# A change to a kernel

A Trainium2 kernel in Tile. Each change is traced through the code before it is run; then its result is given, and at the end why.

## The inputs

From the reference program:

~~~python
D_MODEL = 2048
BATCH = 1
SEQ = 256
DEPTH = 1
CHUNK = 64
SB_HEADS = 8
SB_HEAD_DIM = 128
SB_WIDTH = SB_HEADS * SB_HEAD_DIM
Q_BLOCK = 128
SGU_GROUPS = 8
SGU_GROUP_DIM = 128
SGU_WIDTH = SGU_GROUPS * SGU_GROUP_DIM
SGU_BLOCK = 128
N_BRANCHES = 2
IN_COLS = 3 * SB_WIDTH + 2 * SGU_WIDTH + N_BRANCHES * D_MODEL
N_GROUPS = 4
EXPERTS_PER_GROUP = 8
N_EXPERTS = N_GROUPS * EXPERTS_PER_GROUP
TOP_K_INNER = 2
D_EXPERT = 512
EXPERT_BLOCK = 128
LN_EPS = 1e-5
DEEPNORM_ALPHA = (2.0 * DEPTH) ** 0.25
DEEPNORM_BETA = (8.0 * DEPTH) ** -0.25
kernel_name = "chunk_causal_hybrid_sb_sgu_hmoe_deepnorm"
_drawn_inputs = setup_inputs
def setup_inputs(seed: int = 0) -> dict:
    key = jax.random.key(seed)
    ks = jax.random.split(key, 24)
    f32 = jnp.float32
    d = D_MODEL
    def nrm(k, shape, scale):
        return jax.random.normal(k, shape, f32) * scale
    return {
        "x": nrm(ks[0], (BATCH, SEQ, d), 1.0),
        "c": nrm(ks[1], (BATCH, d), 1.0),
        "w_ada": nrm(ks[2], (DEPTH, d, 6 * d), d ** -0.5),
        "b_ada": nrm(ks[3], (DEPTH, 6 * d), 0.01),
        "w_in": nrm(ks[4], (DEPTH, d, IN_COLS), d ** -0.5),
        "sgu_w": nrm(ks[5], (DEPTH, SGU_GROUPS, SGU_BLOCK, SGU_BLOCK), 0.5 * SGU_BLOCK ** -0.5),
        "sgu_b": 1.0 + nrm(ks[6], (DEPTH, SGU_GROUPS, SGU_BLOCK), 0.02),
        "sgu_ln_g": 1.0 + nrm(ks[7], (DEPTH, SGU_WIDTH), 0.02),
        "sgu_ln_b": nrm(ks[8], (DEPTH, SGU_WIDTH), 0.02),
        "w_proj_a": nrm(ks[9], (DEPTH, SB_WIDTH, d), SB_WIDTH ** -0.5),
        "w_proj_b": nrm(ks[10], (DEPTH, SGU_WIDTH, d), SGU_WIDTH ** -0.5),
        "w_out": nrm(ks[11], (DEPTH, d, d), DEEPNORM_BETA * d ** -0.5),
        "ln1_g": 1.0 + nrm(ks[12], (DEPTH, d), 0.02),
        "ln1_b": nrm(ks[13], (DEPTH, d), 0.02),
        "w_group": nrm(ks[14], (DEPTH, d, N_GROUPS), d ** -0.5),
        "b_group": nrm(ks[15], (DEPTH, N_GROUPS), 0.01),
        "w_router": nrm(ks[16], (DEPTH, d, N_EXPERTS), d ** -0.5),
        "b_router": nrm(ks[17], (DEPTH, N_EXPERTS), 0.01),
        "w_gate": nrm(ks[18], (DEPTH, N_EXPERTS, d, D_EXPERT), d ** -0.5),
        "w_up": nrm(ks[19], (DEPTH, N_EXPERTS, d, D_EXPERT), d ** -0.5),
        "w_down": nrm(ks[20], (DEPTH, N_EXPERTS, D_EXPERT, d), DEEPNORM_BETA * D_EXPERT ** -0.5),
        "ln2_g": 1.0 + nrm(ks[21], (DEPTH, d), 0.02),
        "ln2_b": nrm(ks[22], (DEPTH, d), 0.02),
    }
def setup_inputs(seed=0):
    import zlib
    import numpy as np
    out = dict(_drawn_inputs(seed))
    spreads = {}
    factors = {'b_ada': 4.654,
     'sgu_b': 8.0,
     'sgu_ln_g': 36.078,
     'sgu_ln_b': 36.112,
     'b_group': 64.0,
     'b_router': 19.984,
     'ln2_g': 7.489,
     'ln2_b': 7.803}
    for name, (base, spread) in spreads.items():
        noise = np.random.default_rng([zlib.crc32(name.encode()), seed]).standard_normal(out[name].shape)
        drawn = base * np.exp(spread * noise) if base else spread * noise
        out[name] = __import__('jax').numpy.asarray(drawn.astype(out[name].dtype))
    for name, factor in factors.items():
        out[name] = (out[name] * factor).astype(out[name].dtype)
    return out
~~~

## The kernel

This version passes the check below. Parts that the changes do not touch are left out, as marked.

~~~python
import math
from contextlib import ExitStack
import concourse.bass as bass
import concourse.tile as tile
from concourse import mybir
from concourse._compat import with_exitstack
F32 = mybir.dt.float32
F32R = mybir.dt.float32r
I32 = mybir.dt.int32
AF = mybir.ActivationFunctionType
ALU = mybir.AluOpType
AX = mybir.AxisListType
D = 2048
KT = 16
NT = 2
T = 256
H = 8
G = 8
NE = 32
EPS = 1e-5
ALPHA = 2.0 ** 0.25
FAR = 1000.0
# ... lines 23 to 28 stand in the diff
                 w_gu, w_down, ln1_c, ln1_g, ln1_b, ln2_g, ln2_b, out):
    nc = tc.nc
    E = mybir.EngineType
    ctx.enter_context(tc.manual_schedule(engines={E.SP, E.Pool}))
    cp = ctx.enter_context(tc.tile_pool(name="consts", bufs=1))
    wk = ctx.enter_context(tc.tile_pool(name="work", bufs=1))
    ps = ctx.enter_context(tc.tile_pool(name="psum", bufs=1, space=bass.MemoryType.PSUM))
    V, S, P, TE = nc.vector, nc.scalar, nc.gpsimd, nc.tensor
    def m8(name, dt=F32):
        return wk.tile([128, D], dt, name=name, tag="m8", bufs=NM8)
    def w8(name, dt=F32):
        return wk.tile([128, D], dt, name=name, tag="w", bufs=NW)
    def k4(name, dt=F32):
        return wk.tile([128, 1024], dt, name=name, tag="k4", bufs=1)
# ... lines 43 to 49 stand in the diff
        return ps.tile([128, 512], F32, name=name, tag="pb", bufs=4)
    def blocks(t, n=4):
        return [t[:, 512 * i:512 * (i + 1)] for i in range(n)]
    def row_bcast(v):
        return bass.AP(tensor=v.tensor, offset=v.offset, ap=[[0, 128], [1, D]])
    ring = [cp.tile([128, D], F32, name=f"ring{i}") for i in range(NST)]
    at = [0]
    def chunk(src, cond=None):
        t = ring[at[0] % len(ring)]
        at[0] += 1
        if cond is None:
            nc.sync.dma_start(t, src)
        else:
            nc.sync.dma_start(t, src, cond=cond)
# ... lines 64 to 74 stand in the diff
    S.dma_start(brc, b_r)
    lnc = cp.tile([128, 2, G], F32, name="lnc")
    S.dma_start(lnc, sgu_ln)
    wr = cp.tile([128, KT, 36], F32, name="wr")
# ... lines 79 to 89 stand in the diff
    before = cp.tile([128, 128], F32, name="before")
    P.affine_select(before, ones, [[1, 128]], ALU.is_gt, 0.0, base=0, channel_multiplier=-1)
    notbefore = cp.tile([128, 128], F32, name="notbefore")
    V.tensor_scalar(notbefore, before, -1.0, 1.0, op0=ALU.mult, op1=ALU.add)
    ident = cp.tile([128, 128], F32, name="ident")
# ... lines 95 to 102 stand in the diff
    V.memset(slotc, -1.0)
    for r in range(4):
        P.iota(slotc[32 * r:32 * r + 32, 0:1], pattern=[[0, 1]], base=0, channel_multiplier=1,
               allow_small_or_imprecise_dtypes=True)
    for h in range(2):
        P.iota(slotc[64 * h:64 * h + 64, 1 + h:9:2], pattern=[[64, 4]], base=32, channel_multiplier=1,
               allow_small_or_imprecise_dtypes=True)
# ... lines 110 to 113 left out
    def stats(parts, name):
        st = wk.tile([128, 4, 6], F32, name=f"st_{name}", tag="st", bufs=4)
        for i, p in enumerate(parts):
            V.bn_stats(st[:, i], p)
        return moments(st, len(parts), name)
    def moments(st, n, name):
        mv = wk.tile([128, 4], F32, name=f"mv_{name}", tag="mv", bufs=4)
        V.bn_aggr(mv[:, 0:2], st[:, :n])
        S.activation(mv[:, 3:4], mv[:, 1:2], AF.Sqrt, bias=eps)
# ... lines 123 to 138 stand in the diff
        V.tensor_sub(wl, w, wh)
        return wh, wl
    def split_out(dh, dl, src):
        S.copy(dh, src)
        V.tensor_sub(dl, src, dh)
    def mm3(acc, lh, ll, rh, rl, first, last):
        TE.matmul(acc, lh, rh, start=first, stop=False)
        TE.matmul(acc, lh, rl, start=False, stop=False)
        TE.matmul(acc, ll, rh, start=False, stop=last)
    big = wk.tile([128, KT * SLOTS], F32R, name="hT", tag="big", bufs=1)
    hh, hl = big[:, :2 * D], big[:, 2 * D:4 * D]
    def hT(part, kt, c0=0, c1=256):
        return part[:, kt * 256 + c0:kt * 256 + c1]
    w_at = [0]
    def in_chunk():
# ... lines 154 to 167 stand in the diff
        for kt in range(KT):
            s = slice(kt * 128, (kt + 1) * 128)
            mm3(acc, wh[:, s], wl[:, s], hT(hh, kt), hT(hl, kt), kt == 0, kt == KT - 1)
        return acc
    cols = {n: cp.tile([128, KT], F32, name=n) for n in ("sh1", "sc1", "sh2", "sc2")}
    def ada_quarter(v, s, dst):
        pg = pb(f"pg{v}")
        for c in range(4):
            w = chunk(w_ada1[v, s, c])
# ... lines 177 to 182 stand in the diff
        for b in range(4):
            TE.transpose(pc[:, b * 128:(b + 1) * 128], comp[:, b * 128:(b + 1) * 128], ident)
# ... lines 185 to 201 stand in the diff
            comp = k2(f"comp{v}")
            for h in range(2):
                acc = k4(f"acc{v}")
# ... lines 205 to 228 left out
            else:
# ... lines 230 to 232 left out
                dst = cols["sh2" if v == 3 else "sc2"]
                V.tensor_tensor(dst.rearrange("p (j b) -> p b j", b=4),
                                pc.rearrange("p (b j r) -> p b j r", b=4, j=4)[:, :, :, 0],
                                bcol[:, v * KT:(v + 1) * KT].rearrange("p (j b) -> p b j", b=4), op=ALU.add)
            yield
    ada_it = ada_steps()
# ... lines 239 to 244 stand in the diff
        TE.matmul(prs, ones, sgu[:, i * 512:(i + 1) * 512], start=True, stop=True)
        for g in range(4 * i, 4 * i + 4):
            V.scalar_tensor_tensor(bsg[:, g], prs[:, (g - 4 * i) * 128:(g - 4 * i + 1) * 128], lnc[:, 1, g:g + 1],
# ... lines 248 to 250 left out
    for n in range(NT):
        for g in range(2):
            S.activation(svv[:, n, g * 512:(g + 1) * 512], sva[g][n], AF.Gelu)
# ... lines 254 to 275 stand in the diff
        m = k1("mix")
# ... lines 277 to 283 stand in the diff
    def head(h, qk):
        q, k = qk[:, :256], qk[:, 256:]
        scr = m8("scr")
# ... lines 287 to 291 left out
        S.activation(r[0], r[0], AF.Exp, scale=-1.0)
        S.activation(r[0], r[0], AF.Ln, bias=1.0)
        V.scalar_tensor_tensor(r[1], z, 0.0, r[0], op0=ALU.max, op1=ALU.add)
# ... lines 295 to 318 left out
    mh = [m8(f"mh{i}", F32R) for i in range(2)]
    ml = [m8(f"ml{i}", F32R) for i in range(2)]
    def mT(part, kt, c0=0, c1=256):
        return part[kt // 8][:, (kt % 8) * 256 + c0:(kt % 8) * 256 + c1]
    for i in range(KT):
# ... lines 324 to 328 left out
        wh, wl = split(chunk(w_pr[i]))
        for b, (oh, ol, sg) in enumerate(((oah, oal, sa), (obh, obl, sb))):
            acc = pa(f"pr{i}{b}")[:, :256]
            for k in range(8):
                s = slice((b * 8 + k) * 128, (b * 8 + k + 1) * 128)
                t = slice(k * 256, (k + 1) * 256)
                mm3(acc, wh[:, s], wl[:, s], oh[:, t], ol[:, t], k == 0, k == 7)
# ... lines 336 to 343 stand in the diff
        TE.matmul(pr0[:36, 0:1], wr[:, kt], cols["sh2"][:, kt:kt + 1], start=kt == 0, stop=kt == KT - 1)
    V.tensor_add(c4[:, 3:4], pr0[:36, 0:1], brc)
    V.tensor_mul(wr, wr, cols["sc2"][:, :, None].to_broadcast([128, KT, 36]))
    pr1 = pb("pr1")
    for kt in range(KT):
# ... lines 349 to 351 left out
    rowc = cp.tile([128, 4, 36], F32, name="rowc")
    prc = pb("prc")
# ... lines 354 to 364 stand in the diff
        TE.matmul(pe, ident[32 * j:32 * j + 32, 32 * j:32 * j + 1].to_broadcast([32, 128]),
                  gate1[0][32 * j:32 * j + 32, :], start=True, stop=True)
# ... lines 367 to 437 stand in the diff
        m = rt([NT, 1], name + "m")
        V.tensor_reduce(m, vals, axis=AX.X, op=ALU.max)
        oh = rt([NT, w], name + "o")
        V.tensor_tensor(oh, vals, m.to_broadcast([128, NT, w]), op=ALU.is_equal)
        V.tensor_mul(oh, oh, desc[:, None, :w].to_broadcast([128, NT, w]))
        f = rt([NT, 1], name + "f")
        V.tensor_reduce(f, oh, axis=AX.X, op=ALU.max)
        V.tensor_tensor(oh, oh, f.to_broadcast([128, NT, w]), op=ALU.is_equal)
        return m, oh
# ... lines 447 to 453 stand in the diff
    m1, o1 = first_max(ig, 8, "e1")
    ig2 = rt([NT, 8], "ig2")
    V.scalar_tensor_tensor(ig2, o1, -1e30, ig, op0=ALU.mult, op1=ALU.add)
    m2, o2 = first_max(ig2, 8, "e2")
    ee = rt([2, NT, NE], "ee")
# ... lines 459 to 461 left out
    eh = rt([NT, NE], "eh")
    V.tensor_add(eh, ee[:, 0], ee[:, 1])
    pk = pb("pk")
    TE.matmul(pk[:, 64:96], ones, eh[:, 0], start=True, stop=False)
    TE.matmul(pk[:, 64:96], ones, eh[:, 1], start=False, stop=True)
# ... lines 467 to 472 stand in the diff
    V.tensor_copy(cs[0][:, 32:], pk[:, 64:96])
    for i in range(5):
        a, b = cs[i % 2], cs[1 - i % 2]
        V.tensor_add(b[:, 32:], a[:, 32:], a[:, 32 - (1 << i):64 - (1 << i)])
    first = rt([NE], "first")
    V.tensor_sub(first, cs[1][:, 32:], pk[:, 64:96])
# ... lines 479 to 485 stand in the diff
    V.tensor_reduce(p2, pp, axis=AX.X, op=ALU.add)
    ioslot = k2("ioslot")
    P.iota(ioslot, pattern=[[1, 512]], base=0, channel_multiplier=0, allow_small_or_imprecise_dtypes=True)
# ... lines 489 to 494 left out
    cnt = cp.tile([128, 2 * NE + 1], I32, name="cnt")
    V.tensor_copy(cnt[:, :NE], pk[:, 64:96])
# ... lines 497 to 512 stand in the diff
            TE.matmul(pg, nh[n][:, s], hot[:, n * 512:(n + 1) * 512], start=n == 0, stop=False)
            TE.matmul(pg, nl[n][:, s], hot[:, n * 512:(n + 1) * 512], start=False, stop=n == NT - 1)
        if kt % 2:
            V.tensor_scalar(xs[:, kt, :512], pg, cols["sc2"][:, kt:kt + 1], cols["sh2"][:, kt:kt + 1], op0=ALU.mult,
                            op1=ALU.add)
# ... lines 518 to 568 stand in the diff
    def add_rows(sl, y, done=None):
        for n in range(NT):
            for j in range(4):
                po = pb("po")
                TE.matmul(po, sl(j)[:, n * 128:(n + 1) * 128], y(j), start=True, stop=True)
                s = xa[n][:, 512 * j:512 * (j + 1)]
# ... lines 575 to 587 stand in the diff
                if narrow:
                    for j in range(4):
                        TE.matmul(pn[32 * j:32 * j + 32, :256].rearrange("p (a f) -> p a f", a=2), narrow[0][:, kt],
                                  w[:, k, :, 128 * j:128 * (j + 1)], start=st, stop=sp)
                if wide:
                    for j in range(2):
# ... lines 594 to 600 stand in the diff
            for i in range(w // 128):
                TE.transpose(pt[:, i * 128:(i + 1) * 128], hb[:, i * 128:(i + 1) * 128], ident)
# ... lines 603 to 620 left out
        if narrow:
            el = narrow[1]
            for n in range(4):
                V.tensor_mul(y4[32 * el:32 * el + 32, 512 * n:512 * (n + 1)], pdn[32 * n:32 * n + 32, :],
                             gate2[0][32 * n:32 * n + 32, :])
# ... lines 626 to 636 stand in the diff
        lhs = ident[:32, c0:c1]
        if rep == 128:
            lhs = lhs.to_broadcast([32, 128])
        else:
            t = k1("selt")[:32, :128]
            V.tensor_copy(t.rearrange("p (e s) -> p e s", s=rep), lhs[:, :, None].to_broadcast([32, c1 - c0, rep]))
# ... lines 643 to 667 stand in the diff
                V.tensor_copy(xw, xs[:, :, bass.ds(f + 32, 64)])
# ... lines 669 to 710 stand in the diff
    def a(name):
        return np.asarray(i[name])
    w = a("w_in")[0]
    def turned(c0, n):
        return w[:, c0:c0 + n * 128].reshape(16, 128, n, 128).transpose(2, 1, 0, 3).reshape(n, 128, 2048)
# ... lines 716 to 723 stand in the diff
    w_r = np.concatenate([a("w_group")[0], a("w_router")[0]], 1).reshape(16, 128, 36).transpose(1, 0, 2)
    gu = np.stack([a("w_gate")[0], a("w_up")[0]], 2)
    gu = gu.reshape(32, 8, 2, 128, 2, 512).transpose(0, 1, 3, 2, 4, 5).reshape(32, 8, 128, 2048)
# ... lines 727 to 732 left out
        sgu_wt=a("sgu_w")[0].transpose(2, 0, 1), sgu_b=a("sgu_b")[0],
# ... lines 734 to 737 left out
        ln1_g=a("ln1_g")[0], ln1_b=a("ln1_b")[0], ln2_g=a("ln2_g")[0], ln2_b=a("ln2_b")[0])
    return {n: np.ascontiguousarray(v) for n, v in arrays.items()}
def kernel(**inputs):
# ... lines 741 to 744 left out
    args = [nc.dram_tensor(n, v.shape, mybir.dt.from_np(v.dtype), kind="ExternalInput").ap()
            for n, v in arrays.items()]
    args.append(nc.dram_tensor("out_0", (256, 2048), F32, kind="ExternalOutput").ap())
# ... lines 748 to 751 left out
~~~

## The check

Each version is built for the chip and then run in the instruction-level simulator with its race detector on. The run must end, and the outputs must be finite and agree with the reference within bounds. A version can fail by a data race, a semaphore race, a deadlock, NaN or inf, wrong values, a read of memory that it has not written, or a refusal by the build. The simulator fills memory that was never written with NaN and refuses most reads of bytes that still belong to an earlier tile. Tile gives a tile its slot at its first write; tiles of one tag take their slots in the order in which the code first writes them, while other ready work may be reordered; a deadlock over slots is found when the kernel is built.

## Change 1, to the kernel above

~~~diff
--- before.py
+++ after.py
@@ -23,6 +23,8 @@
 NST = 4
 NW = 6
 NM8 = 8
+A_PACE = (2, 2, 2, 2, 0, 0)
+A_LAST = (1, 1, 1, 1, 1, 1)
 SLOTS = 512 + 64
 @with_exitstack
 def trunk_kernel(ctx, tc, x, c_t, w_ada1, w_ada2, b_ada, b_adac, w_in, sgu_wt, sgu_b, sgu_ln, w_pr, w_o, w_r, b_r,
@@ -43,7 +45,7 @@
     def k2(name, dt=F32):
         return wk.tile([128, 512], dt, name=name, tag="k2", bufs=4)
     def k1(name, dt=F32):
-        return wk.tile([128, 256], dt, name=name, tag="k1", bufs=4)
+        return wk.tile([128, 256], dt, name=name, tag="k1", bufs=5)
     def pa(name):
         return ps.tile([128, 512], F32, name=name, tag="pa", bufs=4)
     def pb(name):
@@ -64,11 +66,6 @@
         return t
     cact = cp.tile([128, KT], F32, name="cact")
     S.dma_start(cact, c_t)
-    X = []
-    for n in range(NT):
-        t = m8(f"x{n}")
-        nc.sync.dma_start(t, x[n * 128:(n + 1) * 128])
-        X.append(t)
     bcol = cp.tile([128, 6 * KT], F32, name="bcol")
     S.dma_start(bcol, b_adac)
     brc = cp.tile([36, 1], F32, name="brc")
@@ -79,11 +76,6 @@
     S.dma_start(wr, w_r)
     l1c = cp.tile([128, 3, KT], F32, name="l1c")
     S.dma_start(l1c[:, 0:2], ln1_c)
-    sgu = m8("sgu")
-    wst = sgu[:, :1024].rearrange("p (g t) -> p g t", g=G)
-    bsg = sgu[:, 1024:].rearrange("p (g t) -> p g t", g=G)
-    S.dma_start(wst, sgu_wt)
-    S.dma_start(bsg, bass.AP(tensor=sgu_b.tensor, offset=sgu_b.offset, ap=[[0, 128], [1, 1024]]))
     ones = cp.tile([128, 128], F32, name="ones")
     V.memset(ones, 1.0)
     V.memset(l1c[:, 2:3], 1.0)
@@ -95,8 +87,6 @@
     P.affine_select(ident, ones, [[1, 128]], ALU.is_equal, 0.0, base=0, channel_multiplier=-1)
     eps = cp.tile([128, 1], F32, name="eps")
     V.memset(eps, EPS)
-    iorow = cp.tile([128, 64], F32, name="iorow")
-    P.iota(iorow, pattern=[[1, 64]], base=0, channel_multiplier=0, allow_small_or_imprecise_dtypes=True)
     desc = cp.tile([128, 8], F32, name="desc")
     P.iota(desc, pattern=[[-1, 8]], base=8, channel_multiplier=0, allow_small_or_imprecise_dtypes=True)
     slotc = cp.tile([128, 9], F32, name="slotc")
@@ -123,16 +113,22 @@
         V.reciprocal(mv[:, 2:3], mv[:, 3:4])
         return mv
     nT = [m8(f"nT{i}") for i in range(2)]
-    for n in range(NT):
-        mv = stats(blocks(X[n]), f"x{n}")
-        V.tensor_scalar(X[n], X[n], mv[:, 0:1], mv[:, 2:3], op0=ALU.subtract, op1=ALU.mult)
-    for kp in range(8):
-        pt = pb(f"pt{kp}")
-        for k in range(2):
-            for n in range(NT):
-                TE.transpose(pt[:, k * 256 + n * 128:k * 256 + (n + 1) * 128],
-                             X[n][:, (2 * kp + k) * 128:(2 * kp + k + 1) * 128], ident)
-        S.copy(nT[kp // 4][:, (kp % 4) * 512:(kp % 4 + 1) * 512], pt)
+    def turn_x():
+        X = []
+        for n in range(NT):
+            t = m8(f"x{n}")
+            nc.sync.dma_start(t, x[n * 128:(n + 1) * 128])
+            X.append(t)
+        for n in range(NT):
+            mv = stats(blocks(X[n]), f"x{n}")
+            V.tensor_scalar(X[n], X[n], mv[:, 0:1], mv[:, 2:3], op0=ALU.subtract, op1=ALU.mult)
+        for kp in range(8):
+            pt = pb(f"pt{kp}")
+            for k in range(2):
+                for n in range(NT):
+                    TE.transpose(pt[:, k * 256 + n * 128:k * 256 + (n + 1) * 128],
+                                 X[n][:, (2 * kp + k) * 128:(2 * kp + k + 1) * 128], ident)
+            S.copy(nT[kp // 4][:, (kp % 4) * 512:(kp % 4 + 1) * 512], pt)
     def split(w):
         wh, wl = w8("wh", F32R), w8("wl", F32R)
         S.copy(wh, w)
@@ -154,14 +150,21 @@
         i = w_at[0]
         w_at[0] += 1
         return split(chunk(w_in[i]))
-    def row_quarter(accs, q):
-        wh, wl = in_chunk()
+    def row_quarter(accs, parts, q, first, last):
+        wh, wl = parts
         for k in range(4):
             kt = 4 * q + k
             s = slice(k * 512, (k + 1) * 512)
             for n in range(NT):
                 mm3(accs[n], hT(hh, kt, n * 128, n * 128 + 128), hT(hl, kt, n * 128, n * 128 + 128),
-                    wh[:, s], wl[:, s], kt == 0, kt == KT - 1)
+                    wh[:, s], wl[:, s], first and k == 0, last and k == 3)
+    def col_quarter(accs, parts, q):
+        wh, wl = parts
+        for t in range(4):
+            for k in range(4):
+                s = slice(k * 512 + t * 128, k * 512 + (t + 1) * 128)
+                mm3(accs[t // 2][:, (t % 2) * 256:(t % 2 + 1) * 256], wh[:, s], wl[:, s], hT(hh, 4 * q + k),
+                    hT(hl, 4 * q + k), k == 0, k == 3)
     def col_tile(name):
         wh, wl = in_chunk()
         acc = pa(name)[:, :256]
@@ -177,6 +180,8 @@
             for k in range(4):
                 TE.matmul(pg[32 * k:32 * k + 32, :], csg[:, 4 * c + k:4 * c + k + 1].to_broadcast([128, 32]),
                           w[:, 512 * k:512 * (k + 1)], start=c == 0, stop=c == 3)
+            if c < 3:
+                yield
         comp = k2(f"comp{v}")
         S.copy(comp, pg)
         pc = pb("pcols")
@@ -185,17 +190,40 @@
         V.tensor_reduce(dst[:, 4 * s:4 * s + 4], pc.rearrange("p (b j r) -> p b j r", b=4, j=4)[:, :, :, 0],
                         axis=AX.X, op=ALU.add)
         V.tensor_add(dst[:, 4 * s:4 * s + 4], dst[:, 4 * s:4 * s + 4], bcol[:, v * KT + 4 * s:v * KT + 4 * s + 4])
+        yield
+    def ada_stage(s):
+        yield from ada_quarter(0, s, cols["sh1"])
+        if s == 0:
+            turn_x()
+        yield from ada_quarter(1, s, cols["sc1"])
+    vt, sut = m8("vt"), m8("sut")
+    vtv = vt.rearrange("p (n c) -> p n c", n=NT)
     sva = [[pa(f"sv{g}{n}") for n in range(NT)] for g in range(2)]
-    va = [[pb(f"va{n}") for n in range(NT)]]
-    for s in range(4):
-        ada_quarter(0, s, cols["sh1"])
-        ada_quarter(1, s, cols["sc1"])
+    def park(dst, acc, first):
+        if first:
+            S.copy(dst, acc)
+        else:
+            V.tensor_add(dst, dst, acc)
+    def in_stage(s):
         for kt in range(4 * s, 4 * s + 4):
             t = nT[kt // 8][:, (kt % 8) * 256:(kt % 8 + 1) * 256]
             V.tensor_scalar(t, t, cols["sc1"][:, kt:kt + 1], cols["sh1"][:, kt:kt + 1], op0=ALU.mult, op1=ALU.add)
             split_out(hT(hh, kt), hT(hl, kt), t)
-        for accs in (sva[0], sva[1], va[0]):
-            row_quarter(accs, s)
+        for g in range(2):
+            row_quarter(sva[g], in_chunk(), s, s == 0, s == 3)
+            yield
+        for g in range(2):
+            accs = [pb(f"v{g}{n}") for n in range(NT)]
+            row_quarter(accs, in_chunk(), s, True, True)
+            for n in range(NT):
+                park(vtv[:, n, g * 512:(g + 1) * 512], accs[n], s == 0)
+            yield
+        for g in range(2):
+            accs = [pb(f"su{g}{n}") for n in range(2)]
+            col_quarter(accs, in_chunk(), s)
+            for n in range(2):
+                park(sut[:, (2 * g + n) * 512:(2 * g + n + 1) * 512], accs[n], s == 0)
+            yield
     gate1, gate2 = [None], [None]
     def ada_steps():
         for v in (2, 3, 4, 5):
@@ -239,6 +267,19 @@
     def ada_step(n=1):
         for _ in range(n):
             next(ada_it, None)
+    for _ in ada_stage(0):
+        pass
+    sgu = m8("sgu")
+    wst = sgu[:, :1024].rearrange("p (g t) -> p g t", g=G)
+    bsg = sgu[:, 1024:].rearrange("p (g t) -> p g t", g=G)
+    for s in range(4):
+        ahead = ada_stage(s + 1) if s < 3 else ada_it
+        for i, _ in enumerate(in_stage(s)):
+            for _ in range(A_PACE[i] if s < 3 else A_LAST[i]):
+                next(ahead, None)
+        if s == 2:
+            nc.sync.dma_start(wst, sgu_wt)
+            nc.sync.dma_start(bsg, bass.AP(tensor=sgu_b.tensor, offset=sgu_b.offset, ap=[[0, 128], [1, 1024]]))
     V.memset(wst[64:128, :, 0:64], 0.0)
     for i in range(2):
         prs = pb(f"prs{i}")
@@ -254,22 +295,10 @@
     for n in range(NT):
         mv = stats(blocks(svv[:, n], 2), f"sv{n}")
         V.tensor_scalar(svv[:, n], svv[:, n], mv[:, 0:1], mv[:, 2:3], op0=ALU.subtract, op1=ALU.mult)
-    vt = m8("vt")
-    vtv = vt.rearrange("p (n c) -> p n c", n=NT)
-    for n in range(NT):
-        S.copy(vtv[:, n, :512], va[0][n])
-    va.append([pa(f"vb{n}") for n in range(NT)])
-    for q in range(4):
-        row_quarter(va[1], q)
-        ada_step()
-    for n in range(NT):
-        S.copy(vtv[:, n, 512:], va[1][n])
+    for g in range(2):
+        S.activation(sut[:, g * 1024:(g + 1) * 1024], sut[:, g * 1024:(g + 1) * 1024], AF.Gelu)
     obh, obl = m8("obh", F32R), m8("obl", F32R)
     for g in range(G):
-        acc = col_tile(f"su{g}")
-        ada_step()
-        u = k1("u")
-        S.activation(u, acc, AF.Gelu)
         pm = pb("pm")[:, :256]
         for n in range(NT):
             TE.matmul(pm[:, n * 128:(n + 1) * 128], svv[:, n, g * 128:(g + 1) * 128], wst[:, g], start=True, stop=True)
@@ -277,7 +306,7 @@
         V.scalar_tensor_tensor(m.rearrange("p (n t) -> p n t", n=NT), pm.rearrange("p (n t) -> p n t", n=NT),
                                lnc[:, 0, g:g + 1], bsg[:, g:g + 1].to_broadcast([128, NT, 128]),
                                op0=ALU.mult, op1=ALU.add)
-        V.tensor_mul(m, m, u)
+        V.tensor_mul(m, m, sut[:, g * 256:(g + 1) * 256])
         split_out(obh[:, g * 256:(g + 1) * 256], obl[:, g * 256:(g + 1) * 256], m)
     oah, oal = m8("oah", F32R), m8("oal", F32R)
     qscale = 128.0 ** -0.5
@@ -336,8 +365,8 @@
             V.tensor_mul(sg, sg, acc)
         P.tensor_add(sa, sa, sb)
         split_out(mT(mh, i), mT(ml, i), sa)
-        ada_step()
-    ada_step(64)
+        if i % 2:
+            ada_step()
     c4 = cp.tile([36, 4], F32, name="c4")
     pr0 = pb("pr0")
     for kt in range(KT):
@@ -354,11 +383,13 @@
     for i in range(4):
         TE.transpose(prc[:, i * 64:i * 64 + 36], c4[:, i:i + 1].to_broadcast([36, 128]), ident[:36, :36])
     V.tensor_copy(rowc, prc[:, :256].rearrange("p (i e) -> p i e", i=4)[:, :, :36])
-    t_ = []
+    big = wk.tile([128, KT * SLOTS], F32, name="tl", tag="big", bufs=1)
+    t_ = [big[:, n * D:(n + 1) * D] for n in range(NT)]
+    l1g, l1b = big[:, 2 * D:3 * D], big[:, 3 * D:4 * D]
     for n in range(NT):
-        t = m8(f"xr{n}")
-        S.dma_start(t, x[n * 128:(n + 1) * 128])
-        t_.append(t)
+        S.dma_start(t_[n], x[n * 128:(n + 1) * 128])
+    S.dma_start(l1g, row_bcast(ln1_g))
+    S.dma_start(l1b, row_bcast(ln1_b))
     g1 = m8("g1")
     for j in range(4):
         pe = pb("pe")
@@ -367,71 +398,121 @@
         S.copy(g1[:, j * 512:(j + 1) * 512], pe)
     dummy = cp.tile([128, 1], F32, name="dummy")
     st1 = [wk.tile([128, 4, 6], F32, name=f"st_t{n}", tag="st", bufs=4) for n in range(NT)]
-    for g in range(4):
-        accs = [pa(f"y{g}{n}") for n in range(NT)]
-        for q in range(4):
-            wh, wl = split(chunk(w_o[g * 4 + q]))
-            for k in range(4):
-                kt = 4 * q + k
-                s = slice(k * 512, (k + 1) * 512)
-                for n in range(NT):
-                    mm3(accs[n], mT(mh, kt, n * 128, n * 128 + 128), mT(ml, kt, n * 128, n * 128 + 128),
-                        wh[:, s], wl[:, s], kt == 0, kt == KT - 1)
+    def residual(g, accs):
         s = slice(g * 512, (g + 1) * 512)
         for n in range(NT):
             y = k2("yt")
             V.tensor_mul(y, accs[n], g1[:, s])
             V.scalar_tensor_tensor(t_[n][:, s], t_[n][:, s], ALPHA, y, op0=ALU.mult, op1=ALU.add)
             V.bn_stats(st1[n][:, g], t_[n][:, s])
+    for g in range(4):
+        accs = [pa(f"y{g}{n}") for n in range(NT)]
+        for q in range(4):
+            wh, wl = split(chunk(w_o[g * 4 + q]))
+            for n in range(NT):
+                for k in range(4):
+                    kt = 4 * q + k
+                    s = slice(k * 512, (k + 1) * 512)
+                    mm3(accs[n], mT(mh, kt, n * 128, n * 128 + 128), mT(ml, kt, n * 128, n * 128 + 128),
+                        wh[:, s], wl[:, s], kt == 0, kt == KT - 1)
+            if q % 2:
+                ada_step()
         if g == 2:
             S.activation(dummy, eps, AF.Sqrt)
-    l1g, l1b = w8("l1g"), w8("l1b")
-    S.dma_start(l1g, row_bcast(ln1_g))
-    S.dma_start(l1b, row_bcast(ln1_b))
+            ada_step(64)
+        if g < 3:
+            residual(g, accs)
+    boundary = ExitStack()
+    boundary.enter_context(tc.manual_schedule(engines={E.PE, E.Activation, E.DVE}))
+    residual(3, accs)
     xa = [w8(f"xa{n}") for n in range(NT)]
+    nh = [m8(f"nh{n}", F32R) for n in range(NT)]
+    nl = [m8(f"nl{n}", F32R) for n in range(NT)]
     nst = at[0] % NST
     ring = ring[nst:] + ring[:nst]
-    ring += [w8(f"ringw{i}") for i in range(2)]
-    nh = [m8(f"nh{n}", F32R) for n in range(NT)]
-    nl = [m8(f"nl{n}", F32R) for n in range(NT)]
-    sc = []
-    for n in range(NT):
+    ring += [w8(f"ringw{i}") for i in range(4)] + [m8(f"ringm{i}") for i in range(4)]
+    at[0] = 0
+    sc = [None, None]
+    plT = pa("plT")[:36, :256]
+    tT = {}
+    def norm_a(n):
         mv = moments(st1[n], 4, f"t{n}")
         V.scalar_tensor_tensor(xa[n], t_[n], mv[:, 0:1], l1g, op0=ALU.subtract, op1=ALU.mult)
         c = wk.tile([128, 8], F32, name=f"sc{n}", tag=f"sc{n}")
         V.scalar_tensor_tensor(xa[n], xa[n], mv[:, 2:3], l1b, op0=ALU.mult, op1=ALU.add, accum_out=c[:, 0:1])
         V.tensor_scalar(c[:, 1:2], c[:, 0:1], -1.0 / D, None, op0=ALU.mult)
+        sc[n] = (mv, c)
+    def norm_b(n):
+        c = sc[n][1]
         S.activation(nh[n], xa[n], AF.Square, bias=c[:, 1:2], accum_out=c[:, 2:3])
         S.activation(c[:, 3:4], c[:, 2:3], AF.Sqrt, bias=eps, scale=1.0 / D)
+    def norm_c(n):
+        mv, c = sc[n]
         V.reciprocal(c[:, 4:5], c[:, 3:4])
         V.tensor_mul(c[:, 5:6], c[:, 1:2], c[:, 4:5])
         V.scalar_tensor_tensor(c[:, 6:7], mv[:, 0:1], -1.0, mv[:, 2:3], op0=ALU.mult, op1=ALU.mult)
-        sc.append((mv, c))
-    plT = pa("plT")[:36, :256]
-    for kp in range(8):
+    def high(n):
+        c = sc[n][1]
+        S.activation(nh[n], xa[n], AF.Identity, bias=c[:, 5:6], scale=c[:, 4:5])
+    def low(n):
+        c = sc[n][1]
+        V.tensor_scalar(t_[n], xa[n], c[:, 1:2], c[:, 4:5], op0=ALU.add, op1=ALU.mult)
+        P.tensor_sub(nl[n], t_[n], nh[n])
+    def turn(kp):
         pt = pb(f"ptr{kp}")
         for k in range(2):
             for n in range(NT):
                 TE.transpose(pt[:, k * 256 + n * 128:k * 256 + (n + 1) * 128],
                              t_[n][:, (2 * kp + k) * 128:(2 * kp + k + 1) * 128], ident)
-        t = k2("tT")
-        S.copy(t, pt)
+        tT[kp] = k2("tT")
+        S.copy(tT[kp], pt)
+    def route(kp):
         for k in range(2):
             kt = 2 * kp + k
-            TE.matmul(plT, wr[:, kt], t[:, k * 256:(k + 1) * 256], start=kt == 0, stop=kt == KT - 1)
+            TE.matmul(plT, wr[:, kt], tT[kp][:, k * 256:(k + 1) * 256], start=kt == 0, stop=kt == KT - 1)
+    norm_a(0)
+    turn(0)
+    turn(1)
+    route(0)
+    turn(2)
+    route(1)
+    norm_b(0)
+    norm_a(1)
+    turn(3)
+    route(2)
+    turn(4)
+    route(3)
+    norm_c(0)
+    high(0)
+    norm_b(1)
+    turn(5)
+    route(4)
+    turn(6)
+    route(5)
+    turn(7)
+    route(6)
+    route(7)
+    norm_c(1)
     lT = k1("lT")
     S.copy(lT[:36], plT)
     pl = pb("pl")
     for n in range(NT):
         TE.transpose(pl[:, n * 64:n * 64 + 36], lT[:36, n * 128:(n + 1) * 128], ident[:36, :36])
+    high(1)
+    low(0)
+    low(1)
     def rt(shape, name):
         return wk.tile([128] + shape, F32, name=name, tag=name)
     lg = rt([NT, 36], "lg")
-    tmp = rt([NT, 36], "tmp")
+    pp = rt([2, NT, NE], "pp")
+    rw = rt([2, NT, NE], "rw")
+    tmp = pp.rearrange("p a n e -> p (a n e)")[:, :NT * 36].rearrange("p (n e) -> p n e", n=NT)
     for n in range(NT):
         mv, c = sc[n]
         V.scalar_tensor_tensor(tmp[:, n], rowc[:, 1], c[:, 6:7], rowc[:, 0], op0=ALU.mult, op1=ALU.add)
         V.scalar_tensor_tensor(tmp[:, n], rowc[:, 2], c[:, 1:2], tmp[:, n], op0=ALU.mult, op1=ALU.add)
+    for n in range(NT):
+        mv, c = sc[n]
         V.scalar_tensor_tensor(lg[:, n], pl[:, n * 64:n * 64 + 36], mv[:, 2:3], tmp[:, n], op0=ALU.mult, op1=ALU.add)
         V.scalar_tensor_tensor(lg[:, n], lg[:, n], c[:, 4:5], rowc[:, 3], op0=ALU.mult, op1=ALU.add)
     def first_max(vals, w, name):
@@ -447,7 +528,7 @@
     gl = lg[:, :, 0:4]
     gm, go = first_max(gl, 4, "g")
     gob = go[:, :, :, None].to_broadcast([128, NT, 4, 8])
-    el = rt([NT, 4, 8], "el")
+    el = rw[:, 0].rearrange("p n (g e) -> p n g e", g=4)
     V.tensor_mul(el, lg[:, :, 4:36].rearrange("p n (g e) -> p n g e", g=4), gob)
     ig = rt([NT, 8], "ig")
     V.tensor_reduce(ig, el.rearrange("p n g e -> p n e g"), axis=AX.X, op=ALU.add)
@@ -467,6 +548,14 @@
     TE.matmul(pk[:, 0:32], before, eh[:, 0], start=True, stop=True)
     TE.matmul(pk[:, 32:64], before, eh[:, 1], start=True, stop=False)
     TE.matmul(pk[:, 32:64], ones, eh[:, 0], start=False, stop=True)
+    ge = rt([NT, 4], "ge")
+    V.tensor_tensor(ge, gl, gm.to_broadcast([128, NT, 4]), op=ALU.subtract)
+    S.activation(ge, ge, AF.Exp)
+    w2 = rt([NT, 1], "w2")
+    V.tensor_sub(w2, m2, m1)
+    S.activation(w2, w2, AF.Exp)
+    far = rt([NT, NE], "far")
+    V.tensor_scalar(far, eh, -FAR, FAR, op0=ALU.mult, op1=ALU.add)
     cs = [rt([64], f"cs{i}") for i in range(2)]
     for i in range(2):
         V.memset(cs[i][:, :32], 0.0)
@@ -479,7 +568,6 @@
     pos = rt([NT, NE], "pos")
     V.tensor_tensor(pos, pk[:, :64].rearrange("p (n e) -> p n e", n=NT), first[:, None, :].to_broadcast([128, NT, NE]),
                     op=ALU.add)
-    pp = rt([2, NT, NE], "pp")
     for k in range(2):
         V.tensor_mul(pp[:, k], ee[:, k], pos)
     p2 = rt([2, NT], "p2")
@@ -497,16 +585,11 @@
     V.tensor_copy(cnt[:, NE + 1:], first)
     mc = rt([1], "mc")
     V.tensor_reduce(mc, pk[:, 64:96], axis=AX.X, op=ALU.max)
+    V.scalar_tensor_tensor(mc, pk[:, 64:65], 64.0, mc, op0=ALU.add, op1=ALU.max)
     V.tensor_copy(cnt[:, NE:NE + 1], mc)
-    n2 = t_
-    for n in range(NT):
-        mv, c = sc[n]
-        S.activation(nh[n], xa[n], AF.Identity, bias=c[:, 5:6], scale=c[:, 4:5])
-        V.tensor_scalar(n2[n], xa[n], c[:, 1:2], c[:, 4:5], op0=ALU.add, op1=ALU.mult)
-        P.tensor_sub(nl[n], n2[n], nh[n])
     xs = wk.tile([128, KT, SLOTS], F32, name="xs", tag="big", bufs=1)
     P.memset(xs[:, :, 512:], 0.0)
-    for kt in range(KT):
+    def gather(kt):
         pg = pb("pgat")
         s = slice(kt * 128, (kt + 1) * 128)
         for n in range(NT):
@@ -518,51 +601,44 @@
         else:
             S.activation(xs[:, kt, :512], pg, AF.Identity, bias=cols["sh2"][:, kt:kt + 1],
                          scale=cols["sc2"][:, kt:kt + 1])
-    ge = rt([NT, 4], "ge")
-    V.tensor_tensor(ge, gl, gm.to_broadcast([128, NT, 4]), op=ALU.subtract)
-    S.activation(ge, ge, AF.Exp)
-    w2 = rt([NT, 1], "w2")
-    V.tensor_sub(w2, m2, m1)
-    S.activation(w2, w2, AF.Exp)
-    pg_ = rt([NT, 1], "pgrp")
-    V.tensor_reduce(pg_, ge, axis=AX.X, op=ALU.add)
-    V.reciprocal(pg_, pg_)
-    w1 = rt([NT, 1], "w1")
-    V.tensor_scalar(w1, w2, 1.0, None, op0=ALU.add)
-    V.reciprocal(w1, w1)
-    V.tensor_mul(w1, w1, pg_)
-    V.tensor_mul(w2, w2, w1)
-    rw = rt([2, NT, NE], "rw")
-    V.tensor_mul(pp[:, 0], ee[:, 0], w1.to_broadcast([128, NT, NE]))
-    V.tensor_mul(pp[:, 1], ee[:, 1], w2.to_broadcast([128, NT, NE]))
-    V.tensor_add(rw[:, 1], pp[:, 0], pp[:, 1])
-    V.tensor_scalar(eh, eh, -FAR, FAR, op0=ALU.mult, op1=ALU.add)
-    V.tensor_tensor(rw[:, 0], pk[:, :64].rearrange("p (n e) -> p n e", n=NT), eh, op=ALU.add)
     rwT = k2("rwT")
-    prt = pb("prt")
-    for a in range(2):
-        for n in range(NT):
-            TE.transpose(prt[:32, a * 256 + n * 128:a * 256 + (n + 1) * 128], rw[:, a, n], ident)
-    V.tensor_copy(rwT[:32], prt[:32, :])
-    ring += [w8(f"ringl{i}") for i in range(2)]
+    def weights():
+        pg_ = rt([NT, 1], "pgrp")
+        V.tensor_reduce(pg_, ge, axis=AX.X, op=ALU.add)
+        V.reciprocal(pg_, pg_)
+        w1 = rt([NT, 1], "w1")
+        V.tensor_scalar(w1, w2, 1.0, None, op0=ALU.add)
+        V.reciprocal(w1, w1)
+        V.tensor_mul(w1, w1, pg_)
+        V.tensor_mul(w2, w2, w1)
+        V.tensor_mul(pp[:, 0], ee[:, 0], w1.to_broadcast([128, NT, NE]))
+        V.tensor_mul(pp[:, 1], ee[:, 1], w2.to_broadcast([128, NT, NE]))
+        V.tensor_add(rw[:, 1], pp[:, 0], pp[:, 1])
+        V.tensor_tensor(rw[:, 0], pk[:, :64].rearrange("p (n e) -> p n e", n=NT), far, op=ALU.add)
+        prt = pb("prt")
+        for a in range(2):
+            for n in range(NT):
+                TE.transpose(prt[:32, a * 256 + n * 128:a * 256 + (n + 1) * 128], rw[:, a, n], ident)
+        V.tensor_copy(rwT[:32], prt[:32, :])
     misc, y4 = m8("misc"), m8("y4")
     g64 = misc[:, :1024].rearrange("p (b c) -> p b c", b=2)
     xnb = [misc[:, 1024 + 512 * i:1536 + 512 * i].rearrange("p (k s) -> p k s", k=KT) for i in range(2)]
-    for b in range(2):
-        pe = pb("pe2")
-        for h in range(2):
-            j = 2 * b + h
-            TE.matmul(pe[64 * h:64 * h + 64, :], ident[32 * j:32 * j + 32, 32 * j:32 * j + 1].to_broadcast([32, 64]),
-                      gate2[0][32 * j:32 * j + 32, :], start=True, stop=True)
-        S.copy(g64[:, b], pe)
+    ring += [m8(f"ringl{i}") for i in range(2)]
+    def gate2_halves():
+        for b in range(2):
+            pe = pb("pe2")
+            for h in range(2):
+                j = 2 * b + h
+                TE.matmul(pe[64 * h:64 * h + 64, :],
+                          ident[32 * j:32 * j + 32, 32 * j:32 * j + 1].to_broadcast([32, 64]),
+                          gate2[0][32 * j:32 * j + 32, :], start=True, stop=True)
+            S.copy(g64[:, b], pe)
     P.memset(y4, 0.0)
     for n in range(NT):
         P.tensor_scalar(xa[n], xa[n], ALPHA, None, op0=ALU.mult)
-    ring += [m8(f"ringm{i}") for i in range(6)]
-    at[0] = 0
     xw = k4("xw").rearrange("p (k s) -> p k s", k=KT)
-    def slot_rows(psl, col):
-        sl = k1("sl")
+    def slot_rows(psl, col, sl=None):
+        sl = k1("sl") if sl is None else sl
         V.tensor_scalar(sl, psl[:, :256], slotc[:, col:col + 1], None, op0=ALU.is_equal)
         V.tensor_mul(sl, sl, psl[:, 256:])
         return sl
@@ -575,13 +651,15 @@
                 V.tensor_add(s, s, po)
                 if done:
                     done(n, j, s)
-    def expert(gu, dn, narrow=None, wide=None):
+    def expert(gu, dn, narrow=None, wide=None, before_c=None, own=None):
         if wide:
             pw = pa("pguw")
         if narrow:
             pn = pa("pgun")
         for c in range(8):
             w = gu[c].rearrange("p (k a f) -> p k a f", k=2, a=2)
+            if before_c:
+                before_c(c)
             for k in range(2):
                 kt = 2 * c + k
                 st, sp = kt == 0, kt == KT - 1
@@ -594,7 +672,8 @@
                         TE.matmul(pw[64 * j:64 * j + 64, :].rearrange("p (a f) -> p a f", a=2), xw[:, kt],
                                   w[:, k, :, 256 * j:256 * (j + 1)], start=st, stop=sp)
         def act(p, w):
-            sg, hb, hbT = k1("sg"), k1("hb"), k1("hbT")
+            sg, hb, hbT = [own[0][:, 256 * i:256 * (i + 1)] for i in range(3)] if own else \
+                (k1("sg"), k1("hb"), k1("hbT"))
             S.activation(sg[:, :w], p[:, :w], AF.Silu)
             V.tensor_mul(hb[:, :w], sg[:, :w], p[:, w:2 * w])
             pt = pa("ptr")
@@ -626,11 +705,11 @@
         if wide:
             ys = []
             for b in range(2):
-                y = k2("yw")
+                y = own[1][:, 512 * b:512 * (b + 1)] if own else k2("yw")
                 V.tensor_mul(y, pdw[b], g64[:, b])
                 ys.append(y)
             psl = wide[0]()
-            sl = [slot_rows(psl, wide[1] + h) for h in range(2)]
+            sl = [slot_rows(psl, wide[1] + h, own and own[0][:, 1024 + 256 * h:1280 + 256 * h]) for h in range(2)]
             add_rows(lambda j: sl[j % 2], lambda j: ys[j // 2])
     def sel_rows(c0, c1, rep):
         psl = pb("psl")
@@ -643,25 +722,73 @@
             lhs = t
         TE.matmul(psl, lhs, rwT[:32], start=True, stop=True)
         return psl
-    l2 = []
-    st2 = [wk.tile([128, 4, 6], F32, name=f"st_o{n}", tag="st", bufs=4) for n in range(NT)]
-    for q in range(NE // 4):
-        for el in range(4):
-            e = 4 * q + el
-            if e == NE - 2:
+    def sources(e):
+        return [w_gu[e, c] for c in range(8)] + [w_down[e, j * 128:(j + 1) * 128] for j in range(4)]
+    def load(e, cond=None, new=0):
+        t = [chunk(a, cond if c >= new else None) for c, a in enumerate(sources(e))]
+        return t[:8], t[8:]
+    def some(e):
+        return nc.sync.value_load(cnt[:1, e:e + 1], min_val=0, max_val=T) > 0
+    def rows0(c):
+        if c == 0:
+            gather(0)
+            gather(1)
+        if c < 7:
+            gather(2 * c + 2)
+            gather(2 * c + 3)
+    def leftovers():
+        r, own = ring[2:], ring[:2]
+        def rest(e, t, rows, i):
+            off = 32 + 64 * i
+            f = nc.vector.value_load(cnt[:1, bass.ds(e + NE + 1, 1)], min_val=0, max_val=512 - off - 1)
+            V.tensor_copy(xw, xs[:, :, bass.ds(f + off, 64)])
+            expert(t[:8], t[8:], None, (rows, 1 + 2 * i), own=own)
+        vm = nc.values_load(cnt[:1, NE:NE + 1], min_val=0, max_val=T + 64)
+        with tc.If(vm > 96):
+            v0 = nc.values_load(cnt[:1, 0:1], min_val=0, max_val=T)
+            with tc.If(v0 > 32):
+                for t, src in zip(r, sources(0)):
+                    nc.sync.dma_start(t, src)
+                rest(0, r, lambda: sel_rows(0, 1, 128), 0)
+            with tc.For_i(0, NE, 1) as e:
+                ve = nc.values_load(cnt[:1, bass.ds(e, 1)], min_val=0, max_val=T)
+                with tc.If(ve > 96):
+                    for t, src in zip(r, sources(bass.ds(e, 1))):
+                        nc.sync.dma_start(t, src.rearrange("a p c -> (a p) c"))
+                    rc = wk.tile([128, 2, NT], F32, name="rc", tag="rc")
+                    V.tensor_copy(rc, rw[:, :, :, bass.ds(e, 1)].rearrange("p a n e -> p a (n e)"))
+                    def rows():
+                        psl = pb("pslf")
+                        for n in range(NT):
+                            for a in range(2):
+                                TE.transpose(psl[:, a * 256 + n * 128:a * 256 + (n + 1) * 128],
+                                             rc[:, a, n:n + 1].to_broadcast([128, 128]), ident)
+                        return psl
+                    rest(e, r, rows, 1)
+                    with tc.If(ve > 160):
+                        rest(e, r, rows, 2)
+                        with tc.If(ve > 224):
+                            rest(e, r, rows, 3)
+    gu, dn = load(0)
+    expert(gu, dn, (xs[:, :, :32], 0), before_c=rows0)
+    weights()
+    gate2_halves()
+    boundary.close()
+    order = list(range(NE))
+    order[30:] = [31, 30]
+    for i, e in enumerate(order):
+        q, el = e // 4, e % 4
+        if i > 0:
+            if i == NE - 2:
+                leftovers()
                 l2 = [chunk(row_bcast(ln2_g)), chunk(row_bcast(ln2_b))]
-                i = at[0] % len(ring)
-                ring = ring[i:] + ring[:i]
-                ring = ring[:-2]
+                r = at[0] % len(ring)
+                ring = (ring[r:] + ring[:r])[:-2]
                 at[0] = 0
-            cond = None
-            if e >= 2:
-                cond = nc.sync.value_load(cnt[:1, e:e + 1], min_val=0, max_val=T) > 0
-            gu = [chunk(w_gu[e, c], cond) for c in range(8)]
-            dn = [chunk(w_down[e, j * 128:(j + 1) * 128], cond) for j in range(4)]
+            gu, dn = load(e, some(e), 2 if i == 1 else 0)
             f = nc.gpsimd.value_load(cnt[:1, NE + 1 + e:NE + 2 + e], min_val=0, max_val=512)
-            P.tensor_copy(xnb[e % 2], xs[:, :, bass.ds(f, 32)])
-            narrow = (xnb[e % 2], el)
+            P.tensor_copy(xnb[i % 2], xs[:, :, bass.ds(f, 32)])
+            narrow = (xnb[i % 2], el)
             v = nc.values_load(cnt[:1, e:e + 1], engines=(E.PE, E.Activation, E.DVE), min_val=0, max_val=T)
             with tc.If(v > 32) as cmp:
                 f = nc.vector.value_load(cnt[:1, NE + 1 + e:NE + 2 + e], min_val=0, max_val=512 - 33)
@@ -669,42 +796,27 @@
                 expert(gu, dn, narrow, (lambda: sel_rows(e, e + 1, 128), 1))
             with cmp.Else():
                 expert(gu, dn, narrow)
-        sl = slot_rows(sel_rows(4 * q, 4 * q + 4, 32), 0)
-        add_rows(lambda j: sl, lambda j: y4[:, 512 * j:512 * (j + 1)])
-    vm = nc.values_load(cnt[:1, NE:NE + 1], min_val=0, max_val=T)
-    with tc.If(vm > 96):
-        with tc.For_i(0, NE, 1) as e:
-            ve = nc.values_load(cnt[:1, bass.ds(e, 1)], min_val=0, max_val=T)
-            with tc.If(ve > 96):
-                at[0] = 0
-                gu = [chunk(w_gu[bass.ds(e, 1), c].rearrange("a p c -> (a p) c")) for c in range(8)]
-                dn = [chunk(w_down[bass.ds(e, 1), j * 128:(j + 1) * 128].rearrange("a p c -> (a p) c"))
-                      for j in range(4)]
-                rc = wk.tile([128, 2, NT], F32, name="rc", tag="rc")
-                V.tensor_copy(rc, rw[:, :, :, bass.ds(e, 1)].rearrange("p a n e -> p a (n e)"))
-                def rows():
-                    psl = pb("pslf")
-                    for n in range(NT):
-                        for a in range(2):
-                            TE.transpose(psl[:, a * 256 + n * 128:a * 256 + (n + 1) * 128],
-                                         rc[:, a, n:n + 1].to_broadcast([128, 128]), ident)
-                    return psl
-                def rest(i):
-                    off = 32 + 64 * i
-                    f = nc.vector.value_load(cnt[:1, bass.ds(e + NE + 1, 1)], min_val=0, max_val=512 - off - 1)
-                    V.tensor_copy(xw, xs[:, :, bass.ds(f + off, 64)])
-                    expert(gu, dn, None, (rows, 1 + 2 * i))
-                rest(1)
-                with tc.If(ve > 160):
-                    rest(2)
-                    with tc.If(ve > 224):
-                        rest(3)
+        if i % 4 == 3:
+            sl = slot_rows(sel_rows(4 * q, 4 * q + 4, 32), 0)
+            if i < NE - 1:
+                add_rows(lambda j: sl, lambda j: y4[:, 512 * j:512 * (j + 1)])
+    sm = wk.tile([128, NT, 8], F32, name="sm", tag="sm")
     for n in range(NT):
-        mv = stats(blocks(xa[n]), f"c{n}")
-        V.scalar_tensor_tensor(xa[n], xa[n], mv[:, 0:1], l2[0], op0=ALU.subtract, op1=ALU.mult)
+        c = sm[:, n]
+        for j in range(4):
+            po = pb("po")
+            TE.matmul(po, sl[:, n * 128:(n + 1) * 128], y4[:, 512 * j:512 * (j + 1)], start=True, stop=True)
+            s = xa[n][:, 512 * j:512 * (j + 1)]
+            V.scalar_tensor_tensor(s, po, 1.0, s, op0=ALU.mult, op1=ALU.add, accum_out=c[:, j:j + 1])
+        V.tensor_reduce(c[:, 4:5], c[:, 0:4], axis=AX.X, op=ALU.add)
+        V.tensor_scalar(c[:, 4:5], c[:, 4:5], -1.0 / D, None, op0=ALU.mult)
+        S.activation(misc if n == 0 else y4, xa[n], AF.Square, bias=c[:, 4:5], accum_out=c[:, 5:6])
+        S.activation(c[:, 6:7], c[:, 5:6], AF.Sqrt, bias=eps, scale=1.0 / D)
+        V.scalar_tensor_tensor(xa[n], xa[n], c[:, 4:5], l2[0], op0=ALU.add, op1=ALU.mult)
+        V.reciprocal(c[:, 7:8], c[:, 6:7])
         for j in range(2):
             s = slice(1024 * j, 1024 * (j + 1))
-            V.scalar_tensor_tensor(xa[n][:, s], xa[n][:, s], mv[:, 2:3], l2[1][:, s], op0=ALU.mult, op1=ALU.add)
+            V.scalar_tensor_tensor(xa[n][:, s], xa[n][:, s], c[:, 7:8], l2[1][:, s], op0=ALU.mult, op1=ALU.add)
             nc.sync.dma_start(out[n * 128:(n + 1) * 128, s], xa[n][:, s])
 def _lay(i):
     import numpy as np
@@ -716,8 +828,8 @@
     def rows(m, c0, n):
         return m[:, c0:c0 + n * 512].reshape(4, 4, 128, n, 512).transpose(3, 0, 2, 1, 4).reshape(n * 4, 128, 2048)
     q, k, ga, gb = turned(0, 8), turned(1024, 8), turned(5120, 16), turned(7168, 16)
-    first = np.stack([rows(w, 4096, 1), rows(w, 4608, 1), rows(w, 2048, 1)], 1).reshape(12, 128, 2048)
-    w_in = np.concatenate([first, rows(w, 2560, 1), turned(3072, 8),
+    first = np.stack([rows(w, c, 1) for c in (4096, 4608, 2048, 2560, 3072, 3584)], 1).reshape(24, 128, 2048)
+    w_in = np.concatenate([first,
                            np.stack([q, k], 1).reshape(16, 128, 2048), np.stack([ga, gb], 1).reshape(32, 128, 2048)])
     pr = np.stack([a("w_proj_a")[0], a("w_proj_b")[0]])
     pr = pr.reshape(2, 8, 128, 16, 128).transpose(3, 2, 0, 1, 4).reshape(16, 128, 2048)
~~~

### Trace

1. Hunks in diff order.
   - Pace tuples are added. `k1` goes from 4 to 5 buffers.
   - The x loads and the `sgu` loads move later. `iorow` goes.
   - `turn_x` is new. `row_quarter` takes first/last flags. `col_quarter` is new.
   - `ada_quarter` yields. `in_stage` parks partial sums in `vt` and `sut`, with v and su on tag pb.
   - The old va and su code goes. Ada pacing changes.
   - x and ln1 rows move into tag "big".
   - The boundary runs PE, Activation and DVE in manual order. `norm_*`, `turn`, `route`, `high` and `low` are split out.
   - `tmp` and `el` become aliases. `far` is new and `mc` changes. `gather` and `weights` are deferred into and after expert 0.
   - The ring has 14 tiles. `leftovers` moves before the last two experts. The final add is fused with the second norm. `w_in` is repacked.

2. Ada pacing. `ada_quarter` yields three times in the loop and once at the end, so a stage is 8 steps. `A_PACE` gives 2+2+2+2 = 8. The eighth `next` runs the `V.tensor_add` that finishes `sc1`. Stage s+1 therefore finds its columns 4(s+1) to 4(s+1)+3 written. Stage 0 is drained first.

3. Weight order. `in_stage` takes sv0, sv1, v0, v1, su0, su1. The host stacks columns 4096, 4608, 2048, 2560, 3072, 3584 on axis 1, giving 4*6 = 24 blocks. The old count was 12+4+8 = 24, so the q/k start is unchanged. For su, g=1, t=3: offset (2+1)*512+256 = 1792 = 7*256, which is what `sut[:, g * 256...]` reads for g=7.

4. Can `col_quarter` lose a sum, with two groups in one bank? t=0 runs k=0..3 to its end before t=1 starts at columns 256. The Trainium skill's PSUM page says the first flag clears bits over the whole bank but leaves data. The finished half gets no further accumulation, so it survives. `park` copies at s==0 and adds later, and each add has one PSUM operand.

5. PSUM slots in the stages. `sva` holds all four pa banks until Gelu. pb carries `pg`, held across yields, plus v or su pairs that are parked before the next yield. With `pg`, v00, v01 and v10 live, v11 needs v00, whose park is already traced. The bank used by the `ada_steps` body is on left-out lines and is not decided here.

6. Ada results before use. `ada_step(64)` before `c4` is gone, while `sh2`, `sc2` and `gate1` are read there. Printed steps before it are 6 + 8, plus whatever the left-out lines give. The yields inside v=2 are also left out. No printed line shows a shortage. Gate2 is completed at the latest by `ada_step(64)` at g==2.

7. Tag m8, 8 slots. x0, x1, nT0, nT1, vt, sut fit. x0 and x1 are free before `sgu`. At merge, obh, obl, oah, oal, mh×2, ml×2 make 8. After that come g1, nh×2, nl×2, then `y4`, ringm0..3, misc, ringl0..1 in first-write order. After g1, mh and ml die, nh×2+nl×2+y4+ringm0..2 = 8.
   Does ringm3 deadlock? It is chunk 11, `dn[3]` of expert 0, and it waits for nh or nl. Their last reader is `gather(15)`, traced at c=6. PE reaches it with gu chunks 0..5 only, and `dn` comes after. No cycle. misc, ringl0 and ringl1 then take the other three freed slots.

8. Tag w, 6 slots: xa×2 plus ringw0..3 = 6, after all wh/wl. Tag big: hT, `tl`, `xs`. `tl` is last read by `P.tensor_sub(nl[n], t_[n], nh[n])`, before `P.memset(xs...)`. Tag k2: at most two `tT` are live (turn(2) precedes route(1)), which fits beside a held gate tile.

9. In-order boundary. All five engines follow program order there, so a data wait points backward. `low` overwrites `t_` after `turn(7)`, so the transposes see raw rows. `norm_b` writes Square junk to `nh`, and `high` rewrites it before `low` and `gather`. `pk` stays in pb until `weights()`, and the gathers rotate the other three.

10. Gather lookahead. c=0 makes kt 0..3, c=1 makes 4,5, and c=6 makes 14,15. Chunk c reads 2c and 2c+1, always written. Expert 0 has first=0, so `xs[:, :, :32]` is its base.

11. Aliases. `tmp` takes 72 of `pp`'s 128 elements and is dead before `pp[:, k]`. `el` in `rw[:, 0]` is dead before `weights`. `far` preserves -FAR*eh+FAR.

12. Unwritten ring tiles. `load(1)` uses chunks 12..23. Chunks 12 and 13 are ringl0 and ringl1, and `new=2` loads them without a condition; the rest were filled by `load(0)`. After 360 chunks, 360 % 14 = 10, so l2 takes ring[10] and ring[11]. Rotation by 12 puts exactly those last, and `[:-2]` drops them.

13. Leftovers. `mc` = max(count0+64, max), so vm > 96 exactly when count0 > 32 or some count > 96. `rest(0, ..., 0)` covers slots 32..95 with slotc columns 1 and 2 (32+p). The loop starts at off 96. `r` has 12 tiles and `own` two others. Slices 0..768 and 1024..1536 are disjoint.

14. End. Experts 31 then 30 both have q=7, so `sl` and `y4` are complete. Accumulated sums give -mean, Square gives variance, and gain then rstd and bias follow. For n=1 the Square writes `y4` after its last matmul. misc has no later reader.

15. Space, near the limit. Large tags: 65536+49152+32768+36864+4096+8192+5120 = 201728 bytes. Against about 208 KiB, about 11,100 remain. Printed small tiles, padded to 32 bytes, come to about 11040. Net growth is 1024+256+64-256-288-256 = 544. The left-out tiles keep the total from closing, and the margin is thin.

16. No fault is established. The riskiest new access is the `ringm3` load behind `nh`/`nl`, closed by the gathers preceding every `dn` use. Remaining risks are the unseen ada yield count and the SBUF total. The forecast is a pass.

Verdict before the run: it passes the check (chance of passing: 77 in 100).

### Result

The version passed the check.

## Why change 1 passed

A near version deadlocked:

~~~text
DeadlockException: Deadlock detected!
Tile yw_17119 (needed by I-17021, BassTileConditionalBlock from kernel.py::726) is waiting for a slot of tag 'k2' of pool 'work' (bufs=4); only 2 of that tag's slots are held (by comp5_5094, rwT_6409), but this control-flow block can't start until as many are free as its body uses.
If the tiles on a line above must be live at the same time, raise bufs= for their tag or give some of them another tag.
  line 845, in kernel: with tile.TileContext(nc) as tc:
~~~

From that version to this one (the hunks that bear on the fault; 17 others are left out):

~~~diff
--- before.py
+++ after.py
@@ -639,5 +652,5 @@
                 if done:
                     done(n, j, s)
-    def expert(gu, dn, narrow=None, wide=None, before_c=None):
+    def expert(gu, dn, narrow=None, wide=None, before_c=None, own=None):
         if wide:
             pw = pa("pguw")
@@ -692,9 +706,9 @@
             ys = []
             for b in range(2):
-                y = k2("yw")
+                y = own[1][:, 512 * b:512 * (b + 1)] if own else k2("yw")
                 V.tensor_mul(y, pdw[b], g64[:, b])
                 ys.append(y)
             psl = wide[0]()
-            sl = [slot_rows(psl, wide[1] + h) for h in range(2)]
+            sl = [slot_rows(psl, wide[1] + h, own and own[0][:, 1024 + 256 * h:1280 + 256 * h]) for h in range(2)]
             add_rows(lambda j: sl[j % 2], lambda j: ys[j // 2])
     def sel_rows(c0, c1, rep):
@@ -723,21 +738,22 @@
             gather(2 * c + 3)
     def leftovers():
+        r, own = ring[2:], ring[:2]
+        def rest(e, t, rows, i):
+            off = 32 + 64 * i
+            f = nc.vector.value_load(cnt[:1, bass.ds(e + NE + 1, 1)], min_val=0, max_val=512 - off - 1)
+            V.tensor_copy(xw, xs[:, :, bass.ds(f + off, 64)])
+            expert(t[:8], t[8:], None, (rows, 1 + 2 * i), own=own)
         vm = nc.values_load(cnt[:1, NE:NE + 1], min_val=0, max_val=T + 64)
         with tc.If(vm > 96):
-            def rest(ve, e, rows, i):
-                off = 32 + 64 * i
-                f = nc.vector.value_load(cnt[:1, bass.ds(e + NE + 1, 1)], min_val=0, max_val=512 - off - 1)
-                V.tensor_copy(xw, xs[:, :, bass.ds(f + off, 64)])
-                expert(gu, dn, None, (rows, 1 + 2 * i))
             v0 = nc.values_load(cnt[:1, 0:1], min_val=0, max_val=T)
             with tc.If(v0 > 32):
-                gu, dn = load(0)
-                rest(v0, 0, lambda: sel_rows(0, 1, 128), 0)
+                for t, src in zip(r, sources(0)):
+                    nc.sync.dma_start(t, src)
+                rest(0, r, lambda: sel_rows(0, 1, 128), 0)
             with tc.For_i(0, NE, 1) as e:
                 ve = nc.values_load(cnt[:1, bass.ds(e, 1)], min_val=0, max_val=T)
                 with tc.If(ve > 96):
-                    gu = [chunk(w_gu[bass.ds(e, 1), c].rearrange("a p c -> (a p) c")) for c in range(8)]
-                    dn = [chunk(w_down[bass.ds(e, 1), j * 128:(j + 1) * 128].rearrange("a p c -> (a p) c"))
-                          for j in range(4)]
+                    for t, src in zip(r, sources(bass.ds(e, 1))):
+                        nc.sync.dma_start(t, src.rearrange("a p c -> (a p) c"))
                     rc = wk.tile([128, 2, NT], F32, name="rc", tag="rc")
                     V.tensor_copy(rc, rw[:, :, :, bass.ds(e, 1)].rearrange("p a n e -> p a (n e)"))
@@ -749,9 +765,9 @@
                                              rc[:, a, n:n + 1].to_broadcast([128, 128]), ident)
                         return psl
-                    rest(ve, e, rows, 1)
+                    rest(e, r, rows, 1)
                     with tc.If(ve > 160):
-                        rest(ve, e, rows, 2)
+                        rest(e, r, rows, 2)
                         with tc.If(ve > 224):
-                            rest(ve, e, rows, 3)
+                            rest(e, r, rows, 3)
     gu, dn = load(0)
     expert(gu, dn, (xs[:, :, :32], 0), before_c=rows0)
~~~

The easiest place to break was the catch-up code in `leftovers`, where scratch tiles are taken inside nested blocks. The message gives the reason for this block: it "can't start until as many are free as its body uses". Tag `k2` has `bufs=4`, and the near version's message says `comp5` and `rwT` hold two, leaving two.

There each wide `expert` call took two tiles by `y = k2("yw")`. The block under `if vm > 96` could call `rest` for expert 0 and then for i = 1, 2, 3, which is eight `yw` requests in the code. How Tile counts the body is not printed, but by the message it wanted more than two.

The passing version makes `y = own[1][:, 512 * b:512 * (b + 1)] if own else k2("yw")`, and `rest` passes `own=own` with `own = ring[:2]`, so these blocks ask for no `k2` slot. `own[0]` likewise replaces the `k1` tiles. The ring tiles already exist: `r, own = ring[2:], ring[:2]` splits 14 into 12 and 2. The ordinary `tc.If(v > 32)` block still takes two `yw`, which fits the two free slots. The near version stopped in the build, so nothing of it reached a chip.

The trace in hindsight. Step 13 came closest: it noted that `own` is two separate tiles with disjoint slices. It never asked what `own` replaces, so the real risk, `k2` slots inside the conditional blocks, was not counted. Step 8 counted `k2` only for `tT`, and step 16 named the `ringm3` load instead. 
The pass settles the build and simulator doubts for this kernel: the SBUF total of step 15, and the ada step count of step 6. Steps 5, 6 and 15 rested on left-out lines.

To carry over. When a change puts a tile-using helper inside nested `If` or loop blocks, and tiles of a tag are held across the block, add up every tile of that tag that the whole body takes and compare it with `bufs` minus the tiles held across the block. Check that scratch passed in by the caller really replaces those requests.
